# A change to a kernel

A Trainium2 kernel in Tile. Each change is traced through the code before it is run; then its result is given, and at the end why.

## The inputs

From the reference program:

~~~python
D_MODEL = 1024
BATCH = 1
SEQ = 1024
DEPTH = 1
D_MIX = D_MODEL
N_MIXERS = 4
GROUP_W = D_MIX // N_MIXERS
HEAD_DIM = 64
N_HEADS_GROUP = GROUP_W // HEAD_DIM
QK_SCALE = HEAD_DIM ** -0.5
POOL_WINDOWS = (2, 4, 8, 16)
POOL_CH = GROUP_W // len(POOL_WINDOWS)
MAX_WINDOW = 16
RWKV_DECAY_LORA = 64
RWKV_A_LORA = 64
RWKV_GATE_LORA = 128
RWKV_COLS = 3 * GROUP_W + RWKV_DECAY_LORA + RWKV_A_LORA + RWKV_GATE_LORA
RWKV_GN_EPS = 64e-5
GLA_GATE_LORA = 16
GLA_GATE_TAU = 16.0
GLA_COLS = 4 * GROUP_W + GLA_GATE_LORA
CHUNK = 64
D_IN = GROUP_W + 4 * GROUP_W + RWKV_COLS + GLA_COLS
D_FF = 2816
NORM_EPS = 1e-6
GATE_FLOOR = 1e-30
kernel_name = 'hymba_style_pool_hgrn2_rwkv7_gla_macaron'
_drawn_inputs = setup_inputs
def setup_inputs(seed: int = 0) -> dict:
    key = jax.random.key(seed)
    ks = jax.random.split(key, 32)
    f32 = jnp.float32
    L, D, G = DEPTH, D_MODEL, GROUP_W
    def dense(k, shape, fan_in):
        return jax.random.normal(k, shape, f32) * fan_in ** -0.5
    def gain(k, shape):
        return 1.0 + 0.1 * jax.random.normal(k, shape, f32)
    def small(k, shape, s):
        return s * jax.random.normal(k, shape, f32)
    return {
        'x': jax.random.normal(ks[0], (BATCH, SEQ, D), f32),
        'norm_ffn1': gain(ks[1], (L, D)),
        'ffn1_w_in': dense(ks[2], (L, D, 2 * D_FF), D),
        'ffn1_w_out': dense(ks[3], (L, D_FF, D), D_FF),
        'norm_mix': gain(ks[4], (L, D)),
        'w_in': dense(ks[5], (L, D, D_IN), D),
        'w_out': dense(ks[6], (L, D_MIX, D), D_MIX),
        'pool_w': dense(ks[7], (L, len(POOL_WINDOWS), POOL_CH, POOL_CH), POOL_CH),
        'pool_b': small(ks[8], (L, G), 0.01),
        'pool_scale': gain(ks[9], (L, G)),
        'hgrn_lb_logits': small(ks[10], (L, G), 0.5),
        'hgrn_norm': gain(ks[11], (L, G)),
        'rwkv_mu': jax.random.uniform(ks[12], (L, RWKV_COLS), f32),
        'rwkv_w0': jax.random.uniform(ks[13], (L, G), f32, -4.0, 0.0),
        'rwkv_w2': dense(ks[14], (L, RWKV_DECAY_LORA, G), RWKV_DECAY_LORA),
        'rwkv_a0': small(ks[15], (L, G), 0.5),
        'rwkv_a2': dense(ks[16], (L, RWKV_A_LORA, G), RWKV_A_LORA),
        'rwkv_g2': dense(ks[17], (L, RWKV_GATE_LORA, G), RWKV_GATE_LORA),
        'rwkv_k_k': 0.85 + small(ks[18], (L, G), 0.1),
        'rwkv_k_a': gain(ks[19], (L, G)),
        'rwkv_r_k': small(ks[20], (L, G), 0.1),
        'rwkv_ln_w': gain(ks[21], (L, G)),
        'rwkv_ln_b': small(ks[22], (L, G), 0.01),
        'gla_w2': dense(ks[23], (L, GLA_GATE_LORA, G), GLA_GATE_LORA),
        'gla_b': small(ks[24], (L, G), 0.5),
        'gla_norm': gain(ks[25], (L, G)),
        'norm_ffn2': gain(ks[26], (L, D)),
        'ffn2_w_in': dense(ks[27], (L, D, 2 * D_FF), D),
        'ffn2_w_out': dense(ks[28], (L, D_FF, D), D_FF),
        'norm_final': gain(ks[29], (D,)),
    }
def setup_inputs(seed=0):
    import zlib
    import numpy as np
    out = dict(_drawn_inputs(seed))
    spreads = {}
    factors = {'pool_b': 8.0, 'rwkv_w2': 2.848, 'rwkv_k_k': 29.744, 'rwkv_ln_b': 26.139}
    for name, (base, spread) in spreads.items():
        noise = np.random.default_rng([zlib.crc32(name.encode()), seed]).standard_normal(out[name].shape)
        drawn = base * np.exp(spread * noise) if base else spread * noise
        out[name] = __import__('jax').numpy.asarray(drawn.astype(out[name].dtype))
    for name, factor in factors.items():
        out[name] = (out[name] * factor).astype(out[name].dtype)
    return out
~~~

## The kernel

This version passes the check below. Parts that the changes do not touch are left out, as marked.

~~~python
import numpy as np
import concourse.bass as bass
import concourse.tile as tile
from concourse import mybir
from concourse.masks import make_identity
F32 = mybir.dt.float32
F32R = mybir.dt.float32r
U32 = mybir.dt.uint32
AF = mybir.ActivationFunctionType
ALU = mybir.AluOpType
AX = mybir.AxisListType
PSUM = bass.MemoryType.PSUM
DRAM = bass.MemoryType.DRAM
P = 128
D = 1024
T = 1024
H = 512
KT = D // P
DFF = 2816
FT = DFF // P
# ... lines 21 to 27 stand in the diff
LAT = dict(vt=1.0, prep=12.0, score=1.7, inv=24.0, m0=0.7, m1=0.8, m2=1.0, m3=1.0, m4=1.0, m5=1.0, ch1=0.8,
           ch2=0.9, ch3=1.1, gn=9.0, gn2=0.8, ga=3.0, fetch=4.0, hg=4.0, z=1.3, lv=1.0, kt=1.0, gs=2.8, go=6.0,
           pool=10.0, decay=2.9, rstd=1.5, consts=14.4, rs0=2.8, rs1=4.2)
C_HQ, C_HF, C_HI, C_HG = 256, 512, 768, 1024
# ... lines 32 to 36 left out
NV = sum(n for _, n in VEC)
GLA_LEVELS = (1, 2, 4, 8, 16, 32)
NCST = P + 64 * len(GLA_LEVELS) + 33
def const_table():
# ... lines 41 to 46 left out
    for i, m in enumerate(GLA_LEVELS):
# ... lines 48 to 56 left out
class PE:
    def __init__(self, tc):
        self.tc, self.nc, self.on, self.last, self.clk = tc, tc.nc, False, None, 0.0
    def _add(self, ins, us):
        if self.on:
            if self.last is not None:
                self.tc.add_manual_dep(ins.ins, self.last.ins.name,
# ... lines 64 to 74 left out
    def transpose(self, out, src, ident):
        n = 1
        for d in out.shape[1:]:
            n *= d
        return self._add(self.nc.tensor.transpose(out, src, ident), max(n * 0.85e-3, 0.03))
# ... lines 80 to 82 left out
class Trunk:
    def __init__(self, tc, ctx, A, out):
# ... lines 85 to 88 left out
        self.cp = ctx.enter_context(tc.tile_pool(name="const", bufs=1))
        self.wp = ctx.enter_context(tc.tile_pool(name="weights", bufs=2))
        self.xp = ctx.enter_context(tc.tile_pool(name="acts", bufs=16))
        self.mm = self.pg = self.px = ctx.enter_context(tc.tile_pool(name="ps", bufs=2, space=PSUM))
        self.flip = 0
        self.dp = ctx.enter_context(tc.tile_pool(name="dram", bufs=1, space=DRAM))
        cp = self.cp
        self.ident = cp.tile([P, P], F32, name="ident")
        make_identity(nc, self.ident)
# ... lines 98 to 107 left out
        nc.vector.memset(self.mhalf, -0.5)
    def wload(self, src, nk, c, splits=2):
        nc = self.nc
        raw = self.wp.tile([P, 1088], F32, name="wraw")
# ... lines 112 to 129 stand in the diff
    def acc3(self, out, pairs, more=False):
        for _ in self.steps3(out, pairs, more):
            pass
    def steps3(self, out, pairs, more=False):
        te = self.te
        n = len(pairs)
        kw = dict(skip_group_check=True) if more else {}
        for i, ((ah, al), (bh, bl)) in enumerate(pairs):
            te.matmul(out, lhsT=ah, rhs=bh, start=i == 0 and not more, stop=False, **kw)
# ... lines 139 to 141 left out
    def split(self, src, scale=None, t=None):
        nc = self.nc
        if t is None:
            t = self.xp.tile([P, 2 * H], F32R, name="xs", bufs=16)
        hi, lo = t[:, 0:H], t[:, H:2 * H]
        if scale is None:
            nc.scalar.copy(hi, src)
            nc.vector.tensor_tensor(lo, src, hi.bitcast(F32), op=ALU.subtract)
        else:
            nc.scalar.activation(hi, src, AF.Identity, scale=scale)
            nc.vector.scalar_tensor_tensor(lo, src, scale, hi.bitcast(F32), op0=ALU.mult, op1=ALU.subtract)
        return hi, lo
    def rtile(self, dt=F32):
        return self.xp.tile([P, 1024], dt, name="gr", bufs=7)
    def gtile(self, dt=F32):
        return self.xp.tile([P, 1024], dt, name="gg", bufs=1)
    def pairs(self):
# ... lines 159 to 174 left out
            t = wk.tile([P, H], F32, name="tmp")
# ... lines 176 to 178 left out
        for _ in self.rstd_steps(h):
            pass
    def rstd_steps(self, h):
        nc, te = self.nc, self.te
        ps = self.px.tile([P, H], F32, name="px")
# ... lines 184 to 190 left out
        pb = self.px.tile([P, H], F32, name="px")
# ... lines 192 to 194 left out
        rb = self.cp.tile([P, H], F32, name="rsb", bufs=2)
# ... lines 196 to 203 left out
    def load_x(self, wk, h, xin):
# ... lines 205 to 209 left out
        nc.vector.tensor_scalar(tok, ss, 1.0 / D, NORM_EPS, op0=ALU.mult, op1=ALU.add)
        nc.gpsimd.tensor_tensor(tok, tok, self.mhalf[:, 0:4], op=ALU.pow)
        pb = self.px.tile([P, H], F32, name="px")
        for j in range(4):
            te.matmul(pb[:, j * P:(j + 1) * P], lhsT=tok[:, j:j + 1].broadcast_to([P, P]), rhs=self.ident,
                      start=True, stop=True)
        rb = self.cp.tile([P, H], F32, name="rsb", bufs=2)
        nc.scalar.copy(rb, pb)
        xg = []
        for k in range(KT):
            ps = self.bank()
            for j in range(4):
                te.transpose(ps[:, j * P:(j + 1) * P], xin[j][:, k * P:(k + 1) * P], self.ident)
            t = wk.tile([P, H], F32, name="tmp")
            nc.vector.scalar_tensor_tensor(t, ps, self.v["g1"][:, k:k + 1], rb, op0=ALU.mult, op1=ALU.mult)
            if k % 2 == 0:
                r = wk.tile([P, 2 * H], F32, name="hx", bufs=3)
                self.xd[k // 2, h] = self.dp.tile([P, 2 * H], F32, name=f"xa{k // 2}_{h}")
            nc.scalar.copy(r[:, k % 2 * H:(k % 2 + 1) * H], ps)
            if k % 2:
                nc.sync.dma_start(self.xd[k // 2, h], r)
            xg.append(t)
        return xg
    def pair_weights(self, wk, w_in, p, off):
        wv = w_in.rearrange("(k p) f -> p k f", p=P)
        ra = self.wp.tile([P, 1088], F32, name="wraw")[:, :KT * P]
        rb = wk.tile([P, KT * P], F32, name="wrawb", bufs=2)
        for i, r in enumerate((ra, rb)):
            o = off + (2 * p + i) * P
            self.nc.sync.dma_start(r.rearrange("p (k c) -> p k c", c=P), wv[:, :, o:o + P])
        return ra, rb
    ORDER7 = (1, 2, 5, 7, 6, 3, 4)
    def left(self, wk, raw, corner=False):
# ... lines 243 to 268 stand in the diff
        b = {n: pool.tile([P, H], F32, name=n) for n, pool in
             (("mm", self.mm), ("pg", self.pg), ("px", self.px), ("pq", self.pq)) if n != "pg" or not corner}
        where = {1: "mm", 6: "mm", 2: "pg", 5: "px", 3: "px", 7: "pq", 4: "pq"}
        kept = {}
        if corner:
            kept[1] = self.tmp(wk)
            nc.sync.dma_start(kept[1], p1)
        def keep(n):
            kept[n] = self.tmp(wk)
            nc.scalar.copy(kept[n], b[where[n]])
        for n, w in zip(self.ORDER7[2 * corner:], self.left(wk, raw, corner)):
            ps = b[where[n]]
            self.acc3(ps, [(w[q], right[n][q]) for q in range(4)], more=n in (3, 4) or n == 6 and not corner)
            if n in (1, 5, 7) or n == 6 and not corner:
                keep(n)
            if n == 2:
                done(0, 0, ps, kept[1])
            elif n == 7:
                nc.gpsimd.tensor_tensor(kept[5], kept[5], kept[7], op=ALU.add)
                if corner:
                    nc.gpsimd.tensor_tensor(kept[5], kept[5], kept[1], op=ALU.add)
            elif n == 6:
                done(1, 1, ps, kept[5])
                if corner:
                    nc.vector.tensor_tensor(kept[1], ps, kept[1], op=ALU.add)
                    kept[6] = kept[1]
            elif n == 3:
                done(0, 1, ps, kept[6])
# ... lines 297 to 303 stand in the diff
            g = self.tmp(wk)
# ... lines 305 to 327 stand in the diff
            self.nc.sync.dma_start(d, x.bitcast(F32))
        put(1, b11)
        put(2, b21)
        t1 = self.sub(b12, b11, b11)
        put(5, t1)
        put(7, self.sub(b22, b12, b12))
        t2 = self.sub(b22, t1, t1)
        put(6, t2)
        put(3, b22)
        put(4, self.sub(b21, t2, t2))
    def put_h(self, u, f, h):
        self.hd[f, h] = self.dp.tile([P, H], F32, name=f"h{self.which}d{f}_{h}")
        self.nc.sync.dma_start(self.hd[f, h], u)
    def tmp(self, wk):
        if self.which == 1:
            return wk.tile([P, H], F32, name="tmp")
        if self.spare is None:
            self.turn = (self.turn + 1) % 8
            t = self.rtile() if self.turn else self.gtile()
            self.spare = t[:, H:2 * H]
            return t[:, 0:H]
        t, self.spare = self.spare, None
        return t
    def sub(self, x, y, out):
        self.nc.vector.tensor_tensor(out, x, y, op=ALU.subtract)
# ... lines 353 to 359 stand in the diff
        first.append(self.pair_weights(wk, w_in, 0, DFF))
        right = {n: [] for n in self.ORDER7}
        x0 = self.load_x(wk, 0, xin0)
        for k in range(KT):
            right[1 if k < 4 else 2].append(self.split(x0[k]))
        g, u = self.pair(wk, first, right, 0)
        for t in (g, g):
            next(t)
        x1 = self.load_x(wk, 1, xin1)
        for t in (u, u):
            next(t)
        T1 = [self.sub(x1[q], x0[q], x0[q]) for q in range(4)]
        right[5] = [self.split(t) for t in T1]
        next(g)
        next(u)
        T3 = [self.sub(x1[4 + q], x1[q], x1[q]) for q in range(4)]
        right[7] = [self.split(t) for t in T3]
        next(g)
        next(u)
        T2 = [self.sub(x1[4 + q], T1[q], T1[q]) for q in range(4)]
        right[6] = [self.split(t, t=self.rtile(F32R) if q < 3 else self.gtile(F32R)) for q, t in enumerate(T2)]
        next(g)
        next(u)
        right[3] = [self.split(x1[4 + q], t=self.rtile(F32R)) for q in range(4)]
        next(g)
        next(u)
        T4 = [self.sub(x0[4 + q], T2[q], T2[q]) for q in range(4)]
        right[4] = [self.split(t, t=wk.tile([P, 2 * H], F32R, name="xe", bufs=4)) for t in T4]
        for t in (g, u):
            for _ in t:
# ... lines 390 to 396 stand in the diff
        self.norm_new()
        for k in range(KT):
            for h in range(2):
                self.norm_tile(wk, gname, k, h)
    def norm_new(self):
        self.xs = [[None, None] for _ in range(KT)]
        self.rs, self.rt, self.sq = [None, None], [None, None], [None, None]
    def norm_tile(self, wk, gname, k, h):
        self.xs[k][h] = self.split(self.x[k, h], self.v[gname][:, k:k + 1])
# ... lines 406 to 412 stand in the diff
        raws = [self.pair_weights(wk, w_in, 0, o) for o in (0, DFF)]
        x0 = [self.x[k, 0] for k in range(KT)]
        x1 = [self.x[k, 1] for k in range(KT)]
        g, u = self.pair(wk, raws, right, 0, self.p1[0])
        def both():
            next(g)
            next(u)
# ... lines 420 to 424 left out
        right[5] = [self.split(t) for t in T1]
        both()
        for k in range(4, KT):
            norm(k)
        T3 = [self.sub(x1[4 + q], x1[q], x1[q]) for q in range(4)]
        right[7] = [self.split(t) for t in T3]
        both()
        T2 = [self.sub(x1[4 + q], T1[q], T1[q]) for q in range(4)]
        more = lambda: wk.tile([P, 2 * H], F32R, name="xe", bufs=12)
        right[6] = [self.split(t, t=more()) for t in T2]
        both()
        right[3] = [self.split(x1[4 + q], t=more()) for q in range(4)]
        both()
        T4 = [self.sub(x0[4 + q], T2[q], T2[q]) for q in range(4)]
        right[4] = [self.split(t, t=more()) for t in T4]
# ... lines 440 to 450 stand in the diff
        self.p1[p] = []
        got = []
        for o in (0, DFF):
            w = self.wload([(wv[:, :, o + 2 * p * P:o + (2 * p + 1) * P], 0, None)], KT, P)
            a, c = self.bank(), self.bank()
            self.acc3(a, [(w[q], self.right[1][q]) for q in range(4)])
            both = wk.tile([P, 2 * H], F32, name="hx", bufs=3)
            k1, t = both[:, 0:H], both[:, H:2 * H]
            nc.scalar.copy(k1, a)
            self.keep_p1(k1, p)
            self.acc3(c, [(w[4 + q], self.right[2][q]) for q in range(4)])
            nc.vector.tensor_tensor(t, c, k1, op=ALU.add)
            got.append(t)
        nc.scalar.activation(got[0], got[0], AF.Silu)
        nc.vector.tensor_tensor(got[1], got[1], got[0], op=ALU.mult)
        self.put_h(got[1], 2 * p, 0)
    def keep_p1(self, t, p):
# ... lines 468 to 521 stand in the diff
                    t = tmp()
                    nc.scalar.activation(t, ps, AF.Identity, scale=0.5)
                    return t
                def onto(t, ps):
# ... lines 526 to 546 stand in the diff
                        else:
# ... lines 548 to 554 stand in the diff
                    else:
# ... lines 556 to 602 stand in the diff
                es.append(wk.tile([P, 2 * H], F32, name="xe", bufs=12))
            return es[-1][:, q % 2 * H:(q % 2 + 1) * H]
        self.etile = etile
        spare = []
        def tmp():
            if not spare:
# ... lines 609 to 654 stand in the diff
        self.final_norm(wk, 7, acc[7])
    def final_sum(self, wk, tt, c, a):
        if c == 0:
            self.ss[tt] = wk.tile([P, 2], F32, name="fss", bufs=8)
        t = wk.tile([P, 2 * H], F32, name="hx", bufs=3)[:, 0:H]
        self.nc.scalar.activation(t, a, AF.Square, accum_out=self.ss[tt][:, c:c + 1])
    def final_norm(self, wk, tt, a):
        nc = self.nc
        ss = self.ss[tt]
        r = wk.tile([P, 1], F32, name="frs", bufs=2)
        nc.gpsimd.tensor_tensor(r, ss[:, 0:1], ss[:, 1:2], op=ALU.add)
# ... lines 666 to 673 stand in the diff
        A, tc, nc = self.A, self.tc, self.nc
        with tc.tile_pool(name="f1", bufs=16) as wk:
            with tc.tile_pool(name="pq", bufs=2, space=PSUM) as self.pq:
                self.ffn1_in(wk, A["ffn1_w_in"][0])
# ... lines 678 to 682 left out
        with tc.tile_pool(name="f2", bufs=2) as wk:
            with tc.tile_pool(name="pq", bufs=2, space=PSUM) as self.pq:
                self.ffn2_in(wk, A["ffn2_w_in"][0])
                self.ffn2_out(wk, A["ffn2_w_out"][0])
    def mixers(self):
        tc = self.tc
        with tc.tile_pool(name="mc", bufs=1) as mc, tc.tile_pool(name="mx", bufs=2) as mx, \
                tc.tile_pool(name="po", bufs=1, space=PSUM) as po, \
                tc.tile_pool(name="py", bufs=1, space=PSUM) as py:
            self.mc, self.mx, self.po, self.py = mc, mx, po, py
            self.spill()
            self.pd, self.stored, self.xe, self.xl, self.hd, self.p1, self.which = {}, {}, {}, {}, {}, {}, 2
            self.plan()
            self.weave()
            self.w_out()
    def weave(self):
        te = self.te
        te.on, te.last, te.clk = True, None, 0.0
        consts = self.mix_consts()
        next(consts)
        self.threads = [Thread(self.rstd_steps(0), LAT["rs0"]), Thread(self.rstd_steps(1), LAT["rs1"]), Thread(self.ysplit()), Thread(consts, LAT["consts"]), Thread(self.rwkv()), Thread(self.gates())]
        dense = self.dense_stream()
        while True:
# ... lines 706 to 714 left out
        te.on = False
    def step(self, t):
# ... lines 717 to 732 left out
        for i, (_, body) in enumerate(jobs):
# ... lines 734 to 736 left out
    def plan(self):
        nc, v, mx = self.nc, self.v, self.mx
        on = {}
# ... lines 740 to 743 left out
                s = mx.tile([P, 528], F32, name="raw", bufs=2)[:, :H]
# ... lines 745 to 748 left out
            s = mx.tile([P, 528], F32, name="raw", bufs=2)[:, :H]
# ... lines 750 to 758 left out
        def plain(key, c0, post=None, hs=(0, 1)):
# ... lines 760 to 866 left out
        self.xd = {}
# ... lines 868 to 881 left out
    def fetch(self, tag, *key, bufs=4):
        t = self.mx.tile([P, H], F32, name=tag, bufs=bufs)
        self.nc.sync.dma_start(t, self.pd[key])
        return t
# ... lines 886 to 890 left out
    def wtok(self, c0, ga):
# ... lines 892 to 894 left out
        for kh in range(2):
            ks = slice(kh * 4, kh * 4 + 4)
            src = [(wv[:, ks, c0:c0 + 256], 0, 256)]
# ... lines 898 to 902 left out
        ps = self.mm.tile([P, H], F32, name="mm")
        yield from self.steps3(ps, [(w[k], self.xs[k][h]) for k in range(KT)])
        return ps
    def dense_p(self, w, key, hs, post=None):
# ... lines 907 to 913 left out
    def dense_mixed(self, w, j, key, hs, post=None):
        nc = self.nc
        for h in hs:
            ps = yield from self.dense(w, h)
            raw = self.mx.tile([P, 528], F32, name="raw", bufs=2)
# ... lines 919 to 930 left out
    def dense_tok(self, w, key, ga, hs):
        nc, te = self.nc, self.te
        n = 256 + (16 if ga is not None else 0)
        for h in hs:
            v = [self.stile().rearrange("p (j c) -> p j c", j=4) for _ in range(2)]
            gt = self.mx.tile([P, 4, 16], F32, name="gat", bufs=2) if ga is not None else None
            for j in range(4):
# ... lines 938 to 940 left out
                for pr in range(2):
                    nc.scalar.activation(v[pr][:, j], ps[:, pr * P:(pr + 1) * P], AF.Identity,
                                         scale=self.rt[h][:, j:j + 1])
# ... lines 944 to 951 left out
        ps = self.px.tile([P, H], F32, name="px")
        for j in range(4):
            te.transpose(ps[0:16, j * P:(j + 1) * P], gt[:, j], self.ident)
        g = self.mx.tile([P, 528], F32, name="raw", bufs=2)
# ... lines 956 to 959 left out
            ps = self.px.tile([P, H], F32, name="px")
            te.matmul(ps, lhsT=self.glaw[0:16, pr * P:(pr + 1) * P], rhs=g[0:16, :H], start=True, stop=True)
            l = self.mx.tile([P, 528], F32, name="raw", bufs=2)[:, :H]
# ... lines 963 to 975 left out
    def rwkv_unit(self, pr, h):
# ... lines 977 to 985 left out
        ps = self.px.tile([P, H], F32, name="px")
        te.matmul(ps, lhsT=self.w2a2[0:64, cs], rhs=wa[0:64], start=True, stop=True)
        sg = self.ttile()
        nc.scalar.activation(sg[:, :H], ps, AF.Sigmoid, bias=col("w0"))
        ps = self.px.tile([P, H], F32, name="px")
        te.matmul(ps, lhsT=self.w2a2[64:128, cs], rhs=wa[64:128], start=True, stop=True)
# ... lines 992 to 1005 left out
        ps = self.px.tile([P, H], F32, name="px")
# ... lines 1007 to 1030 left out
        ps = self.px.tile([P, H], F32, name="px")
# ... lines 1032 to 1042 left out
        for c2 in range(4):
            ps = self.px.tile([P, 4, P], F32, name="px")
            hd = c2 // 2
# ... lines 1046 to 1062 left out
            ps = self.px.tile([P, 4, P], F32, name="px")
# ... lines 1064 to 1067 left out
        ps = self.px.tile([P, H], F32, name="px")
# ... lines 1069 to 1075 left out
        ps = self.py.tile([P, H], F32, name="py")
# ... lines 1077 to 1155 left out
        ps = self.px.tile([P, H], F32, name="px")
        te.matmul(ps, lhsT=self.g2[:, cs], rhs=xg, start=True, stop=True)
        nc.scalar.copy(t[:, :H], ps)
        yield LAT["gn2"]
        ps = self.px.tile([P, H], F32, name="px")
# ... lines 1161 to 1164 left out
    def inverse(self, Ak):
# ... lines 1166 to 1182 left out
        xd = self.dp.tile([64, 16, 16], F32, name="xd", bufs=2)
# ... lines 1184 to 1194 left out
            ps = self.px.tile([P, H], F32, name="px")
# ... lines 1196 to 1200 left out
        ps = self.px.tile([P, H], F32, name="px")
# ... lines 1202 to 1208 left out
        ps = self.px.tile([P, H], F32, name="px")
# ... lines 1210 to 1221 left out
        ps = self.px.tile([P, 16, 32], F32, name="px")
# ... lines 1223 to 1226 left out
        ps = self.px.tile([P, 16, 32], F32, name="px")
# ... lines 1228 to 1231 left out
        ps = self.px.tile([P, 16, 32], F32, name="px")
# ... lines 1233 to 1242 left out
    def attend(self, pr, h, q, k, la, V, S):
# ... lines 1244 to 1254 left out
        def queries(i):
            m, nb, qv, kv, cv = views(i)
# ... lines 1257 to 1267 left out
        ps = self.px.tile([P, H], F32, name="px")
# ... lines 1269 to 1274 left out
        for i, m in enumerate(levels):
            m, nb, qv, kv, cv = views(i)
# ... lines 1277 to 1291 left out
        ps = self.pg.tile([P, 4, P], F32, name="pg")
# ... lines 1293 to 1297 left out
        ps = self.pg.tile([P, H], F32, name="pg")
# ... lines 1299 to 1310 left out
        for hd in range(2):
# ... lines 1312 to 1337 left out
        ps = self.pg.tile([P, H], F32, name="pg")
        for j in range(4):
            te.transpose(ps[:, j * P:(j + 1) * P], o[:, j * P:(j + 1) * P], self.ident)
        nc.vector.tensor_tensor(gate, ps, gate, op=ALU.mult)
# ... lines 1342 to 1395 left out
    def dense_pool(self, wt, tl, hs):
        nc, mx = self.nc, self.mx
        for h in hs:
            ps = yield from self.dense(wt, h)
            raw = mx.tile([P, 528], F32, name="raw", bufs=2)
# ... lines 1401 to 1409 left out
            src, lo = raw, 0
            done = {}
            for ps_, sh in seq:
# ... lines 1413 to 1418 left out
                src = dst
# ... lines 1420 to 1432 left out
        ps = self.px.tile([P, H], F32, name="px")
        te.matmul(ps, lhsT=self.pw[:, tl], rhs=w, start=True, stop=True)
# ... lines 1435 to 1451 left out
    def wout_early(self, w, n):
# ... lines 1453 to 1457 left out
        x = self.mx.tile([P, 528], F32, name="raw", bufs=2)[:, :H]
        nc.sync.dma_start(x, self.xd[n // 2, 0][:, n % 2 * H:(n % 2 + 1) * H])
        ps = self.mm.tile([P, H], F32, name="mm")
        yield from self.steps3(ps, [(w[k], self.ys[k]) for k in self.ORDER])
        nc.vector.tensor_tensor(x, ps, x, op=ALU.add)
        self.xe[n] = self.dp.tile([P, H], F32, name=f"xe{n}")
# ... lines 1464 to 1474 left out
    def corner_sum(self, w, p):
        nc = self.nc
        t, b = [], []
        for o in (0, 4):
            b.append(self.mm.tile([P, H], F32, name="mm"))
# ... lines 1480 to 1482 left out
        for ps in b:
# ... lines 1484 to 1489 left out
        self.p1[p] = []
        t = yield from self.corner_sum(w, p)
        self.eg = self.mx.tile([P, 528], F32, name="raw", bufs=2)[:, :H]
# ... lines 1493 to 1497 left out
    def w_out(self):
# ... lines 1499 to 1505 left out
        self.right = {1: [], 2: []}
        self.sq[1] = None
        for n in range(KT):
# ... lines 1509 to 1513 left out
            self.acc3(ps, [(w[k], ys[k]) for k in self.ORDER])
            nc.vector.tensor_tensor(x, ps, x, op=ALU.add)
            self.xl[n] = self.dp.tile([P, H], F32, name=f"xl{n}")
            nc.sync.dma_start(self.xl[n], x)
# ... lines 1518 to 1526 left out
            self.right[1 + n // 4].append(self.split(x0))
        self.rstd(1)
def host_layout(inp):
    f = lambda n: np.ascontiguousarray(inp[n])
    col = lambda a: np.ascontiguousarray(np.asarray(a).reshape(-1, P).T)
    src = {"g1": "norm_ffn1", "gm": "norm_mix", "g2": "norm_ffn2", "mu": "rwkv_mu", "pool_b": "pool_b",
# ... lines 1533 to 1535 left out
    arr = {"vec": np.concatenate([col(inp[src[n]]) for n, _ in VEC], axis=1)}
    arr["cst"] = const_table()
    arr["msk"] = arr["cst"][:, P:P + 64 * len(GLA_LEVELS)].astype(np.int32).view(np.uint32)
    arr["norm_final"] = np.asarray(inp["norm_final"]).reshape(1, D)
    for n in ("x", "ffn1_w_in", "ffn1_w_out", "w_in", "w_out", "pool_w", "rwkv_w2", "rwkv_a2", "rwkv_g2",
              "rwkv_ln_w", "gla_w2", "ffn2_w_in", "ffn2_w_out"):
        arr[n] = f(n)
    return {k: np.ascontiguousarray(v) for k, v in arr.items()}
def kernel(**inputs):
    from contextlib import ExitStack
# ... lines 1546 to 1552 stand in the diff
        arrays[f"in_{n}"] = a
    out = nc.dram_tensor("out", (1, T, D), F32, kind="ExternalOutput").ap()
    with tile.TileContext(nc) as tc, ExitStack() as ctx:
        Trunk(tc, ctx, A, out).run()
    r = _run(nc, [arrays], core_ids=[0])
    return r.results[0]["out"]
~~~

## The check

Each version is built for the chip and then run in the instruction-level simulator with its race detector on. The run must end, and the outputs must be finite and agree with the reference within bounds. A version can fail by a data race, a semaphore race, a deadlock, NaN or inf, wrong values, a read of memory that it has not written, or a refusal by the build. The simulator fills memory that was never written with NaN and refuses most reads of bytes that still belong to an earlier tile. Tile gives a tile its slot at its first write; tiles of one tag take their slots in the order in which the code first writes them, while other ready work may be reordered; a deadlock over slots is found when the kernel is built. The race detector takes semaphore waits and drains, with what follows from them, as order. Queue order serves between TensorE's matmuls and transposes, except in the row-tile case below; on another engine it does not order a compute instruction's write after an earlier compute instruction's read, whatever the distance. It also counts as data races, when nothing orders them, two engines on one PSUM bank and 32-partition quadrant, reads included; two matmuls from different row tiles of one tiling mode into one bank and quadrant; and two Pool instructions in which different Q7 cores both read or both write the same 16 partitions, the cores being counted from each operand's start partition. A wait on an engine's compute instruction covers its earlier compute instructions. Most reads of SBUF or PSUM bytes last written under another tensor's name are refused, padding included.

## Change 1, to the kernel above

~~~diff
--- before.py
+++ after.py
@@ -21,7 +21,9 @@
 NORM_EPS = 1e-6
 GN_EPS = 64e-5
 GATE_FLOOR = 1e-30
-CORNERS, MORE, STRASSEN, URGENT = 4, 2, 9, 80
+CORNERS, MORE, URGENT = 4, 4, 80
+PLAIN = {1: FT // 2 - 1, 2: 0}
+ORDER2 = (0, 1, 8, 2, 3, 9, 4, 5, 6, 7, 10)
 RC = float(np.exp(-0.5))
 JOBS = ("wa rkv0 gv gqk0 gqk1 hi rkv1 hfq0 gg0 hfq1 gg1 xg hg0 hg1 pool0 pool1",
         "wa rkv0 gv gg0 gqk0 gqk1 rkv1 hfq0 hfq1 hi gg1 xg hg0 hg1 pool0 pool1")
@@ -112,18 +114,15 @@
         rv = raw[:, :nk * c].rearrange("p (k c) -> p k c", c=c)
         for ap, off, n in src:
             nc.sync.dma_start(rv[:, :, off:off + (n or c)], ap)
-        step = nk // splits
-        res = []
+        hi, lo = self.wtiles()
+        n = nk * c // splits
         for s in range(splits):
-            hi = self.wp.tile([P, 544], F32R, name="whi", bufs=4)
-            lo = self.wp.tile([P, 544], F32R, name="wlo", bufs=4)
-            sl = slice(s * step * c, (s + 1) * step * c)
-            n = step * c
-            nc.scalar.copy(hi[:, :n], raw[:, sl])
-            nc.vector.tensor_tensor(lo[:, :n], raw[:, sl], hi[:, :n].bitcast(F32), op=ALU.subtract)
-            for j in range(step):
-                res.append((hi[:, j * c:(j + 1) * c], lo[:, j * c:(j + 1) * c]))
-        return res
+            sl = slice(s * n, (s + 1) * n)
+            nc.scalar.copy(hi[:, sl], raw[:, sl])
+            nc.vector.tensor_tensor(lo[:, sl], raw[:, sl], hi[:, sl].bitcast(F32), op=ALU.subtract)
+        return [(hi[:, j * c:(j + 1) * c], lo[:, j * c:(j + 1) * c]) for j in range(nk)]
+    def wtiles(self):
+        return self.wp.tile([P, 1088], F32R, name="whi", bufs=2), self.wp.tile([P, 1088], F32R, name="wlo", bufs=2)
     def bank(self):
         self.flip ^= 1
         return self.mm.tile([P, H], F32, name="mm" if self.flip else "pg")
@@ -243,26 +242,24 @@
         nc = self.nc
         ra, rb = raw
         a11, a12, a21, a22 = ra[:, 0:H], ra[:, H:2 * H], rb[:, 0:H], rb[:, H:2 * H]
-        def add(x, y, op):
-            t = wk.tile([P, H], F32, name="wsum", bufs=3)
-            nc.vector.tensor_tensor(t, x, y, op=op)
-            return t
-        def halves(a):
-            hi = self.wp.tile([P, 544], F32R, name="whi", bufs=4)
-            lo = self.wp.tile([P, 544], F32R, name="wlo", bufs=4)
-            nc.scalar.copy(hi[:, :H], a)
-            nc.vector.tensor_tensor(lo[:, :H], a, hi[:, :H].bitcast(F32), op=ALU.subtract)
-            return [(hi[:, j * P:(j + 1) * P], lo[:, j * P:(j + 1) * P]) for j in range(4)]
+        def operands(a, n):
+            hi, lo = self.wtiles()
+            nc.scalar.copy(hi[:, :n * H], a)
+            nc.vector.tensor_tensor(lo[:, :n * H], a, hi[:, :n * H].bitcast(F32), op=ALU.subtract)
+            for o in range(0, n * H, H):
+                yield [(hi[:, o + j * P:o + (j + 1) * P], lo[:, o + j * P:o + (j + 1) * P]) for j in range(4)]
         if not corner:
-            yield halves(a11)
-            yield halves(a12)
-        s1 = add(a21, a22, ALU.add)
-        yield halves(s1)
-        s2 = add(s1, a11, ALU.subtract)
-        yield halves(add(a11, a21, ALU.subtract))
-        yield halves(s2)
-        yield halves(add(a12, s2, ALU.subtract))
-        yield halves(a22)
+            yield from operands(ra[:, 0:2 * H], 2)
+        s13 = wk.tile([P, 2 * H], F32, name="wsum", bufs=2)
+        s24 = wk.tile([P, 2 * H], F32, name="wsum", bufs=2)
+        s1, s3, s2, s4 = s13[:, 0:H], s13[:, H:2 * H], s24[:, 0:H], s24[:, H:2 * H]
+        nc.vector.tensor_tensor(s1, a21, a22, op=ALU.add)
+        nc.vector.tensor_tensor(s3, a11, a21, op=ALU.subtract)
+        yield from operands(s13, 2)
+        nc.vector.tensor_tensor(s2, s1, a11, op=ALU.subtract)
+        nc.vector.tensor_tensor(s4, a12, s2, op=ALU.subtract)
+        yield from operands(s24, 2)
+        yield from operands(rb[:, H:2 * H], 1)
     def seven(self, wk, raw, right, done, p1=None):
         nc = self.nc
         corner = p1 is not None
@@ -297,7 +294,7 @@
             elif n == 4:
                 done(1, 0, ps, kept[6])
             yield
-    def pair(self, wk, raws, right, p, p1=(None, None)):
+    def pair(self, wk, raws, right, p, p1=(None, None), keep=None):
         nc = self.nc
         gate, us = {}, {}
         def gated(i, h, ps, other):
@@ -305,23 +302,29 @@
             nc.vector.tensor_tensor(g, ps, other, op=ALU.add)
             nc.scalar.activation(g, g, AF.Silu)
             gate[i, h] = g
+        plain = p == PLAIN[self.which]
         def up(i, h, ps, other):
             u = us[i, h] = self.tmp(wk)
             nc.vector.tensor_tensor(u, ps, other, op=ALU.add)
             nc.vector.tensor_tensor(u, u, gate[i, h], op=ALU.mult)
-            if p >= STRASSEN:
+            if plain and keep is None:
                 self.put_h(u, 2 * p + i, h)
+            elif plain:
+                keep[i, h] = self.split(u)
         def ups():
-            if p1[0] is not None and p < STRASSEN:
+            if p1[0] is not None and not plain:
                 us[0, 0] = self.tmp(wk)
                 nc.sync.dma_start(us[0, 0], self.hd[2 * p, 0])
             yield from self.seven(wk, raws[1], right, up, p1[1])
-            if p < STRASSEN:
-                self.put_seven(wk, us, p)
+            if not plain:
+                self.put_seven(wk, us, p, keep)
         return self.seven(wk, raws[0], right, gated, p1[0]), ups()
-    def put_seven(self, wk, us, p):
+    def put_seven(self, wk, us, p, keep):
         b11, b12, b21, b22 = us[0, 0], us[0, 1], us[1, 0], us[1, 1]
         def put(n, t):
+            if keep is not None:
+                keep[p, n] = self.split(t)
+                return
             x = wk.tile([P, 2 * H], F32R, name="hx", bufs=3)
             self.split(t, t=x)
             d = self.hs[p, n] = self.dp.tile([P, 2 * H], F32, name=f"hs{self.which}_{p}_{n}")
@@ -353,7 +356,7 @@
         return out
     def ffn1_in(self, wk, w_in):
         nc = self.nc
-        self.xd, self.hd, self.hs, self.which = {}, {}, {}, 1
+        self.xd, self.hd, self.hs, self.kept, self.which = {}, {}, {}, {}, 1
         xin0 = self.fetch_x([wk.tile([P, D], F32, name="xe", bufs=4) for _ in range(4)], 0)
         first = [self.pair_weights(wk, w_in, 0, 0)]
         xin1 = self.fetch_x([self.rtile() for _ in range(4)], 1)
@@ -390,7 +393,7 @@
                 pass
         for p in range(1, FT // 2):
             raws = [self.pair_weights(wk, w_in, p, o) for o in (0, DFF)]
-            for t in self.pair(wk, raws, right, p):
+            for t in self.pair(wk, raws, right, p, keep=self.kept if p == PLAIN[1] else None):
                 for _ in t:
                     pass
     def norm_operands(self, wk, gname):
@@ -406,7 +409,7 @@
         self.sumsq_add(wk, h, self.x[k, h])
     def ffn2_in(self, wk, w_in):
         nc = self.nc
-        self.which, self.spare, self.turn, self.hs = 2, None, 0, {}
+        self.which, self.spare, self.turn, self.hs, self.kept = 2, None, 0, {}, {}
         right = self.right
         for p in range(CORNERS, CORNERS + MORE):
             self.corner(wk, w_in, p)
@@ -440,11 +443,19 @@
         for t in (g, u):
             for _ in t:
                 pass
-        for p in range(1, FT // 2):
+        for p in ORDER2[1:]:
             raws = [self.pair_weights(wk, w_in, p, o) for o in (0, DFF)]
-            for t in self.pair(wk, raws, right, p, self.p1.get(p, (None, None))):
-                for _ in t:
-                    pass
+            last = p == FT // 2 - 1
+            g, u = self.pair(wk, raws, right, p, self.p1.get(p, (None, None)), self.kept if last else None)
+            for _ in g:
+                pass
+            if last:
+                for n in self.ORDER7:
+                    t = self.xp.tile([P, 2 * H], F32R, name="xs", bufs=16)
+                    self.fetch_hs(t, p - 1, n)
+                    self.kept[p - 1, n] = (t[:, 0:H], t[:, H:2 * H])
+            for _ in u:
+                pass
     def corner(self, wk, w_in, p):
         nc = self.nc
         wv = w_in.rearrange("(k p) f -> p k f", p=P)
@@ -468,54 +479,66 @@
         d = self.dp.tile([P, H], F32, name=f"p1_{p}_{len(self.p1[p])}")
         self.nc.sync.dma_start(d, t)
         self.p1[p].append(d)
-    def out_seven(self, wk, w_out, slot, tmp):
+    def fetch_hs(self, t, p, n):
+        self.tc.keep_in_program_order(self.nc.sync.dma_start(t.bitcast(F32), self.hs[p, n]))
+    def ahead(self, slot, pairs):
+        hs = {}
+        def steps():
+            for n in self.ORDER7:
+                for r, p in enumerate(pairs):
+                    t = slot()
+                    self.fetch_hs(t, p, n)
+                    hs[n, r] = (t[:, 0:H], t[:, H:2 * H])
+                    yield
+        return hs, steps()
+    def out_seven(self, wk, w_out, slot, tmp, blocks, hs, early, before=None, after=None):
         nc = self.nc
         wo = w_out.rearrange("(f p) d -> p f d", p=P)
         E = [None] * 4
-        blocks = [(0, STRASSEN % 2)] if STRASSEN % 2 else []
-        blocks += [(b, 2) for b in range(STRASSEN % 2, STRASSEN, 2)]
-        def weights(b0, nb, q):
+        nb, n = 2, 2 * P
+        two = lambda t: t[:, :2 * n].rearrange("p (j r c) -> p j r c", j=2, c=P)
+        def fetch(b0, q):
             raw = self.wp.tile([P, 1088], F32, name="wraw")[:, :nb * 512]
-            nc.sync.dma_start(raw.rearrange("p (f c) -> p f c", c=256),
-                              wo[:, 2 * b0:2 * b0 + 2 * nb, q * 256:(q + 1) * 256])
+            self.tc.keep_in_program_order(nc.sync.dma_start(
+                raw.rearrange("p (f c) -> p f c", c=256), wo[:, 2 * b0:2 * b0 + 2 * nb, q * 256:(q + 1) * 256]))
+            return raw
+        def weights(raw):
             a = raw.rearrange("p (r j i c) -> p i j r c", j=2, i=2, c=P)
-            n = nb * P
-            two = lambda t: t[:, :2 * n].rearrange("p (j r c) -> p j r c", j=2, c=P)
-            def halves(src, m):
-                hi = self.wp.tile([P, 544], F32R, name="whi", bufs=4)
-                lo = self.wp.tile([P, 544], F32R, name="wlo", bufs=4)
-                v = lambda t: two(t) if m == 2 else two(t)[:, 0]
+            def halves(src, m, at, tiles):
+                hi, lo = [t[:, at:at + m * n] for t in tiles]
+                v = lambda t: t.rearrange("p (j r c) -> p j r c", j=m, c=P)
                 nc.scalar.copy(v(hi), src)
                 nc.vector.tensor_tensor(v(lo), src, v(hi).bitcast(F32), op=ALU.subtract)
                 return [[(hi[:, k * n + r * P:k * n + (r + 1) * P], lo[:, k * n + r * P:k * n + (r + 1) * P])
                          for r in range(nb)] for k in range(m)]
-            yield from halves(a[:, 0], 2)
-            s13 = wk.tile([P, H], F32, name="wsum", bufs=3)
-            s24 = wk.tile([P, H], F32, name="wsum", bufs=3)
+            tiles = self.wtiles()
+            yield from halves(a[:, 0], 2, 0, tiles)
+            s = wk.tile([P, 2 * H], F32, name="wsum", bufs=2)
+            s13, s24 = s[:, 0:H], s[:, H:2 * H]
             s1, s3, s2, s4 = two(s13)[:, 0], two(s13)[:, 1], two(s24)[:, 0], two(s24)[:, 1]
             nc.vector.tensor_tensor(s1, a[:, 1, 0], a[:, 1, 1], op=ALU.add)
             nc.vector.tensor_tensor(s3, a[:, 0, 0], a[:, 1, 0], op=ALU.subtract)
-            yield from halves(two(s13), 2)
+            yield from halves(two(s13), 2, 2 * n, tiles)
             nc.vector.tensor_tensor(s2, s1, a[:, 0, 0], op=ALU.subtract)
             nc.vector.tensor_tensor(s4, a[:, 0, 1], s2, op=ALU.subtract)
-            yield from halves(two(s24), 2)
-            yield from halves(a[:, 1, 1], 1)
-        i = 0
-        for b0, nb in blocks:
-            hs = {}
-            for n in self.ORDER7:
-                for r in range(nb):
-                    t = slot(i)
-                    i += 1
-                    nc.sync.dma_start(t.bitcast(F32), self.hs[b0 + r, n])
-                    hs[n, r] = (t[:, 0:H], t[:, H:2 * H])
-            if b0 == 0:
-                self.load_acc()
-            last = b0 + nb == STRASSEN
+            tiles = self.wtiles()
+            yield from halves(two(s24), 2, 0, tiles)
+            yield from halves(a[:, 1, 1:2], 1, 2 * n, tiles)
+        for i, b0 in enumerate(blocks):
+            last = i == len(blocks) - 1
+            nhs, load = ({}, iter(())) if last else self.ahead(slot, (blocks[i + 1], blocks[i + 1] + 1))
+            done = 0
             for q in range(4):
+                if i == 0 and before is not None:
+                    before(q)
+                raw = fetch(b0, q)
+                while done < (early * (q + 1) // 3 if q < 3 else 99):
+                    done += 1
+                    if next(load, self) is self:
+                        done = 99
                 na, nb_ = 2 * q, 2 * q + 1
                 x = self.x
-                b = {n: pool.tile([P, H], F32, name=n) for n, pool in
+                b = {n_: pool.tile([P, H], F32, name=n_) for n_, pool in
                      (("mm", self.mm), ("pg", self.pg), ("px", self.px), ("pq", self.pq))}
                 where = {1: "mm", 6: "mm", 2: "pg", 5: "px", 3: "px", 7: "pq", 4: "pq"}
                 def half(ps):
@@ -526,21 +549,21 @@
                     nc.vector.scalar_tensor_tensor(t, ps, 0.5, t, op0=ALU.mult, op1=ALU.add)
                 def plus(t, y, eng=nc.gpsimd):
                     eng.tensor_tensor(t, t, y, op=ALU.add)
-                for n, w in zip(self.ORDER7, weights(b0, nb, q)):
-                    ps = b[where[n]]
-                    self.acc3(ps, [(w[r], hs[n, r]) for r in range(nb)], more=n in (3, 4, 6))
-                    if n == 1:
+                for m, w in zip(self.ORDER7, weights(raw)):
+                    ps = b[where[m]]
+                    self.acc3(ps, [(w[r], hs[m, r]) for r in range(nb)], more=m in (3, 4, 6))
+                    if m == 1:
                         p1 = half(ps)
-                    elif n == 2:
+                    elif m == 2:
                         onto(x[na, 0], ps)
                         plus(x[na, 0], p1)
-                    elif n == 5:
+                    elif m == 5:
                         p5 = half(ps)
-                    elif n == 7:
+                    elif m == 7:
                         p7 = half(ps)
                         plus(p5, p7)
                         plus(x[nb_, 1], p5)
-                    elif n == 6:
+                    elif m == 6:
                         if E[q] is None:
                             E[q] = self.etile(wk, q)
                             nc.scalar.activation(E[q], ps, AF.Identity, scale=0.5)
@@ -548,7 +571,7 @@
                             onto(E[q], ps)
                         if last:
                             plus(x[nb_, 1], E[q])
-                    elif n == 3:
+                    elif m == 3:
                         onto(x[na, 1], ps)
                         if last:
                             plus(x[na, 1], E[q])
@@ -556,47 +579,51 @@
                         onto(x[nb_, 0], ps)
                         if last:
                             plus(x[nb_, 0], E[q], nc.vector)
+                    if last and q == 3 and after is not None:
+                        after(m)
+            hs = nhs
     def ffn1_out(self, wk, w_out):
-        nc = self.nc
+        nc, tc = self.nc, self.tc
         wo = w_out.rearrange("(f p) d -> p f d", p=P)
         self.x = self.pairs()
-        def load_acc():
-            for k2 in range(KT // 2):
-                for h in range(2):
-                    self.x[2 * k2, h]
-                    nc.sync.dma_start(self.x["t", k2, h], self.xd[k2, h])
-        self.load_acc = load_acc
         self.etile = lambda wk, q: wk.tile([P, H], F32, name="tmp")
-        def slot(i):
+        count = [0]
+        def slot():
+            i = count[0]
+            count[0] += 1
             if i % 14 < 11:
                 return self.xp.tile([P, 2 * H], F32R, name="xs", bufs=16)
             return wk.tile([P, 2 * H], F32R, name="xe", bufs=4)
-        self.out_seven(wk, w_out, slot, lambda: wk.tile([P, H], F32, name="tmp"))
-        def h_tile(f, h):
-            t = wk.tile([P, H], F32, name="tmp")
-            nc.sync.dma_start(t, self.hd[f, h])
-            return self.split(t)
-        b0, nb = 2 * STRASSEN, FT - 2 * STRASSEN
-        hs = [[h_tile(f, h) for h in range(2)] for f in range(b0, b0 + nb)]
+        f0 = 2 * PLAIN[1]
+        hs, load = self.ahead(slot, (0, 1))
+        def wraw(n):
+            raw = self.wp.tile([P, 1088], F32, name="wraw")[:, :512]
+            tc.keep_in_program_order(nc.sync.dma_start(raw.rearrange("p (f c) -> p f c", c=256),
+                                                       wo[:, f0:f0 + 2, n * P:(n + 2) * P]))
+            return raw
         for n in range(0, KT, 2):
-            w = self.wload([(wo[:, b0:b0 + nb, n * P:(n + 2) * P], 0, None)], nb, 256)
+            raw = wraw(n)
+            for h in range(2):
+                self.x[n, h]
+                tc.keep_in_program_order(nc.sync.dma_start(self.x["t", n // 2, h], self.xd[n // 2, h]))
+            for _ in range(4):
+                next(load, None)
+            hi, lo = self.wtiles()
+            nc.scalar.copy(hi[:, :512], raw)
+            nc.vector.tensor_tensor(lo[:, :512], raw, hi[:, :512].bitcast(F32), op=ALU.subtract)
             for c in range(2):
                 for h in range(2):
                     ps = self.bank()
-                    self.acc3(ps, [((w[f][0][:, c * P:(c + 1) * P], w[f][1][:, c * P:(c + 1) * P]), hs[f][h])
-                                   for f in range(nb)])
+                    o = lambda i: slice(i * 256 + c * P, i * 256 + (c + 1) * P)
+                    self.acc3(ps, [((hi[:, o(i)], lo[:, o(i)]), self.kept[i, h]) for i in range(2)])
                     x = self.x[n + c, h]
                     nc.vector.scalar_tensor_tensor(x, ps, 0.5, x, op0=ALU.mult, op1=ALU.add)
+        self.out_seven(wk, w_out, slot, lambda: wk.tile([P, H], F32, name="tmp"), (0, 2, 4, 6, 8), hs, 6)
     def ffn2_out(self, wk, w_out):
-        nc = self.nc
+        nc, tc = self.nc, self.tc
         wo = w_out.rearrange("(f p) d -> p f d", p=P)
         self.ss = {}
         self.x = self.pairs()
-        def load_acc():
-            for n in range(KT):
-                for h in range(2):
-                    nc.sync.dma_start(self.x[n, h], (self.xl if h else self.xe)[n])
-        self.load_acc = load_acc
         es = []
         def etile(wk, q):
             if q % 2 == 0:
@@ -609,46 +636,55 @@
                 t = wk.tile([P, 2 * H], F32, name="hx", bufs=3)
                 spare.extend((t[:, H:2 * H], t[:, 0:H]))
             return spare.pop()
-        def slot(i):
+        count = [0]
+        def slot():
+            i = count[0]
+            count[0] += 1
             if i % 14 < 9:
                 return self.xp.tile([P, 2 * H], F32R, name="xs", bufs=16)
             return wk.tile([P, 2 * H], F32R, name="xe", bufs=12)
-        self.out_seven(wk, w_out, slot, tmp)
-        gf = wk.tile([P, D], F32, name="xe", bufs=12)
+        def load_acc(q):
+            for n in (2 * q, 2 * q + 1):
+                for h in range(2):
+                    tc.keep_in_program_order(nc.sync.dma_start(self.x[n, h], (self.xl if h else self.xe)[n]))
+        acc = [[None, None] for _ in range(8)]
+        tiles = {}
+        def token_major(tt, c):
+            h, j = tt // 4, tt % 4
+            if c == 0:
+                tiles[tt] = wk.tile([P, D], F32, name="xe", bufs=12)
+            ps = self.px.tile([P, H], F32, name="px")
+            for k in range(4):
+                nc.tensor.transpose(ps[:, k * P:(k + 1) * P], self.x[c * 4 + k, h][:, j * P:(j + 1) * P], self.ident)
+            acc[tt][c] = tiles[tt][:, c * H:(c + 1) * H]
+            nc.scalar.copy(acc[tt][c], ps)
+        def after(m):
+            i = self.ORDER7.index(m)
+            token_major(i, 0)
+            if i == 6:
+                token_major(7, 0)
+        f0 = 2 * PLAIN[2]
+        p0 = FT // 2 - 2
+        hs = {(n, r): self.kept[p0 + r, n] for n in self.ORDER7 for r in range(2)}
+        self.out_seven(wk, w_out, slot, tmp, (p0, 1, 3, 5, 7), hs, 12, load_acc, after)
+        gf = wk.tile([P, D], F32, name="wrawb", bufs=2)
         nc.scalar.dma_start(gf, self.A["norm_final"].broadcast_to([P, D]))
         self.gf = gf
-        acc = [[None, None] for _ in range(8)]
-        def token_major(h):
-            for j in range(4):
-                tile_ = wk.tile([P, D], F32, name="xe", bufs=12)
-                for c in range(2):
-                    ps = self.px.tile([P, H], F32, name="px")
-                    for k in range(4):
-                        nc.tensor.transpose(ps[:, k * P:(k + 1) * P], self.x[c * 4 + k, h][:, j * P:(j + 1) * P],
-                                            self.ident)
-                    t = tile_[:, c * H:(c + 1) * H]
-                    nc.scalar.copy(t, ps)
-                    acc[h * 4 + j][c] = t
         def h_tile(f, h):
             t = tmp()
             nc.sync.dma_start(t, self.hd[f, h])
             return self.split(t)
-        def out_tile(tt, c, hs, w):
-            h, j = tt // 4, tt % 4
-            ps = self.bank()
-            self.acc3(ps, [((hs[f][h][0][:, j * P:(j + 1) * P], hs[f][h][1][:, j * P:(j + 1) * P]), w[f])
-                           for f in range(len(w))])
-            nc.vector.scalar_tensor_tensor(acc[tt][c], ps, 0.5, acc[tt][c], op0=ALU.mult, op1=ALU.add)
-        b0, nb = 2 * STRASSEN, FT - 2 * STRASSEN
-        hs = [[h_tile(f, h) for h in range(2)] for f in range(b0, b0 + nb)]
-        token_major(0)
-        token_major(1)
+        hp = [[h_tile(f, h) for h in range(2)] for f in (f0, f0 + 1)]
         for c in range(2):
-            w = []
-            for f in range(0, nb, 2):
-                w += self.wload([(wo[:, b0 + f:b0 + f + 2, c * H:(c + 1) * H], 0, None)], 2, H)
+            w = self.wload([(wo[:, f0:f0 + 2, c * H:(c + 1) * H], 0, None)], 2, H, 1)
             for tt in range(8):
-                out_tile(tt, c, hs, w)
+                h, j = tt // 4, tt % 4
+                if c == 0:
+                    token_major(tt, 1)
+                ps = self.bank()
+                self.acc3(ps, [((hp[f][h][0][:, j * P:(j + 1) * P], hp[f][h][1][:, j * P:(j + 1) * P]), w[f])
+                               for f in range(2)])
+                nc.vector.scalar_tensor_tensor(acc[tt][c], ps, 0.5, acc[tt][c], op0=ALU.mult, op1=ALU.add)
                 self.final_sum(wk, tt, c, acc[tt][c])
                 if c == 1 and tt > 0:
                     self.final_norm(wk, tt - 1, acc[tt - 1])
@@ -666,8 +702,13 @@
         nc.gpsimd.tensor_scalar(r, r, 1.0 / D, NORM_EPS, op0=ALU.mult, op1=ALU.add)
         nc.gpsimd.tensor_tensor(r, r, self.mhalf[:, 0:1], op=ALU.pow)
         for c in range(2):
-            fin = nc.vector.scalar_tensor_tensor(a[c], a[c], r, self.gf[:, c * H:(c + 1) * H], op0=ALU.mult, op1=ALU.mult)
-            self.tc.keep_in_program_order(fin)
+            g = self.gf[:, c * H:(c + 1) * H]
+            if c == 0 or tt == 7:
+                self.tc.keep_in_program_order(
+                    nc.vector.scalar_tensor_tensor(a[c], a[c], r, g, op0=ALU.mult, op1=ALU.mult))
+            else:
+                nc.scalar.activation(a[c], a[c], AF.Identity, scale=r)
+                nc.gpsimd.tensor_tensor(a[c], a[c], g, op=ALU.mult)
             eng = nc.sync if c == 0 else nc.scalar
             eng.dma_start(self.out[0, tt * P:(tt + 1) * P, c * H:(c + 1) * H], a[c])
     def run(self, mix=True):
@@ -1546,7 +1587,7 @@
     import concourse.bacc as _bacc
     from concourse.bass_utils import run_bass_kernel_spmd as _run
     arr = host_layout({k: np.asarray(v) for k, v in inputs.items()})
-    nc = _bacc.Bacc("TRN2", target_bir_lowering=False, num_devices=1)
+    nc = _bacc.Bacc("TRN2", target_bir_lowering=False, num_devices=1, dynamic_dma_scratch_size=8192)
     A, arrays = {}, {}
     for n, a in arr.items():
         A[n] = nc.dram_tensor(f"in_{n}", a.shape, mybir.dt.from_np(a.dtype), kind="ExternalInput").ap()
~~~

### Trace

1. Hunks in order.
- Constants: `MORE` 2→4, `STRASSEN` removed, `PLAIN = {1: 10, 2: 0}`, `ORDER2`.
- `wload`, `wtiles`: "whi" and "wlo" become [128,1088] × 2 slots each.
- `left`: operands split in pairs; "wsum" becomes [128,1024] × 2.
- `pair`, `put_seven`, `ffn1_in`: `keep` holds splits in "xs" (16 slots); FFN1 keeps pair 10.
- `ffn2_in`: `ORDER2`; pair 9 is fetched and pair 10 is kept, both in "xs".
- `out_seven`, `ahead`: prefetch of the next block; `before` and `after` hooks.
- `ffn1_out`: plain pair first. `ffn2_out`: `after` calls `token_major`, which takes "px" tiles; `gf` moves to "wrawb".
- `final_norm`: half 1 moves to ScalarE and GpSimd. `Bacc`: scratch 8192.

2. Space. "whi" was 4×2176 = 8704 B and is now 2×4352 = 8704 B; "wlo" is the same. "wsum" grows from 6144 to 8192 B in each FFN pool. The SBUF page of the Trainium skill gives the descriptor scratch as 16 KiB, so 8192 frees 8 KiB against 2 KiB of growth.

3. `left`. Yield order: a11, a12, s1, s3, s2, s4, a22. The removed code yielded a11, a12, s1, a11−a21, s2, a12−s2, a22, which is identical. `g` and `u` interleave over two whi slots: g takes one tile for n=1,2, u takes the other. g's third step needs its first tile back, and both readers are already issued. For "wsum": g writes s13; u writes s13; g, at n=6, must write s24, a third tile. Can a slot free? g's s13 is read by `s2 = s1 - a11`, the very instruction that first writes g's s24. u's s13 is read by u's `s2`, which first writes u's s24. This needs the loop with real order.

4. The interleave in `ffn1_in`, pair 0, `corner` False. `for t in (g, g): next(t)` runs n=1,2; `(u, u)` the same. `next(g)` at n=5: tiles s13g and s24g are declared, and s13g is first written (slot A). `next(u)` at n=5: s13u is first written (slot B). n=7 for both: the second yield of `operands(s13, 2)`, no new tile. `next(g)` at n=6: `nc.vector.tensor_tensor(s2, s1, a11, op=ALU.subtract)` writes s24g and reads s13g.
- A slot is given at first write, so s24g held nothing at its `tile()` call.
- Order of first writes in the code: s13g, s13u, s24g, s24u. With `bufs=2` the first two fill the tag.
- s13g is released only after all its accessors, among them g's `s2` instruction, which waits for a slot for s24g.
- s13u is released only after u's `s2` instruction, which waits for a slot for s24u, written after s24g.
- Neither slot frees: a cycle over "wsum" slots.

5. Does the passing code's count agree? It had `bufs=3` with single sums. g n=5: s1g. u n=5: s1u. g n=7: s2g (third slot, reads s1g, which then frees once its split is done), then s3g takes that slot. u n=7: s2u takes s3g's slot after its split, then s3u takes s1u's. The third slot broke the cycle there; the new code removes it while doubling the tile size.

6. Could Tile reorder out of it? Same-tag tiles are first written in code order, so s13u is written before s24g on every schedule. Is there another pool holding "wsum"? Both generators come from `self.pair(wk, first, right, 0)` with one `wk`, pool "f1"; the explicit `bufs=2` in `wk.tile([P, 2 * H], F32, name="wsum", bufs=2)` sets the count. Both tiles carry `name="wsum"`, so they share the tag. The printed lines of `seven` show one `yield` per n, after `zip` has pulled one item from `left`, which confirms the positions used in step 4.

7. `ffn2_in`, pair 0, corner. `zip(self.ORDER7[2:], left(corner=True))` with `both()` five times: n=5 writes s13g, then s13u; n=7; n=6 writes s24g. The same cycle recurs in pool "f2". Pairs p≥1 run `g` to the end before `u`: s13, s24, then the next s13 after the first is released, which fits two slots.

8. "xs" in `ffn1_out`. Right operands 1, 2, 5, 7 hold 16 slots through FFN1. In pair 10 `keep[i, h] = self.split(u)` first runs in `ups` at n=2, after the last read of right[1], which frees four slots; four keeps follow. Then 14 prefetches take 11 "xs" and 3 "xe": 4+11 = 15. `early` 6: counts 2, 4, 6 at q=0,1,2; the keeps are released by then, so 11+5 = 16 fits five, and the sixth needs a slot freed only at q=3. At q=2 `6*3//3 = 6`, so six "xs" loads (i=14..19) meet 11 live: 17 tiles. The sixth DMA is kept in program order ahead of q=3's `fetch`, which the q=3 matmuls need before any slot frees. In block 0 this is a second possible cycle; what `keep_in_program_order` enforces is not printed.

9. `ffn2_in` last pair: 7 fetches into "xs" before `u` runs, with right 1, 2, 5, 7 holding 16. Pair 10 is no corner (corners are 0..7), so `u` still reads them; fetches get slots as n=1, 2 finish, and `put_seven` adds 7: 14 in all. `self.hs[9, n]` is written earlier, since 9 precedes 10 in `ORDER2`. `u`'s `hx` traffic is gone with `keep`, so no sync DMA of `u` visibly queues behind the fetches; `raws` were issued before them.

10. Coverage. FFN1: plain pair 10 plus blocks 0,2,4,6,8 cover pairs 0..9. FFN2: blocks 9,1,3,5,7 cover 1..10, plain pair 0 reads `hd[0..1, h]`; `hd[0,0]` comes from the left-out corner code. `after` at q=3 transposes k=0..3, final since q=1. "px" has 2 slots: `b["px"]` holds one, the transposes rotate through the other.

11. `final_norm`. ScalarE `scale=r` is a [128,1] fp32 SBUF pointer; GpSimd reads SBUF only, both operands from partition 0. Legal operands.

12. Weighing. The "wsum" cycle of steps 4 to 6 follows from printed lines and holds on every schedule, in the first pair of FFN1; it ranks above the possible "xs" cycle of step 8, which is of the same kind. A deadlock over slots is found at the build, so the forecast is a deadlock before any simulation.

Verdict before the run: it deadlocks (chance of passing: 4 in 100).

### Result

The version deadlocked.

~~~text
DeadlockException: Deadlock detected!
Tile wraw_701 (needed by I-703, InstDMACopy from kernel.py::238) is waiting for a slot of tag 'wraw' (without tag= or offset=, a tile's tag is its name) of pool 'weights' (bufs=2); all of that tag's slots are held by wraw_106, wraw_94.
Tile wrawb_702 (needed by I-704, InstDMACopy from kernel.py::238) is waiting for a slot of tag 'wrawb' (without tag= or offset=, a tile's tag is its name) of pool 'f1' (bufs=2); all of that tag's slots are held by wrawb_107, wrawb_95.
Tile wsum_415 (needed by I-520, InstTensorTensor from kernel.py::259) is waiting for a slot of tag 'wsum' (without tag= or offset=, a tile's tag is its name) of pool 'f1' (bufs=2); all of that tag's slots are held by wsum_414, wsum_436.
If the tiles on a line above must be live at the same time, raise bufs= for their tag or give some of them another tag.
  line 1596, in kernel: with tile.TileContext(nc) as tc, ExitStack() as ctx:
~~~

## Trying a fix

Step 4 found it: wsum_415 is g's s24, first written by I-520; wsum_414 and wsum_436 are g's and u's s13. The wraw and wrawb lines follow. A third "wsum" slot is needed. Step 8's "xs" overrun, larger in `ffn2_out` (14 kept, 9 fetched), can be removed with ring-ordered slots.

~~~diff
--- before.py
+++ after.py
@@ -251,6 +251,6 @@
         if not corner:
             yield from operands(ra[:, 0:2 * H], 2)
-        s13 = wk.tile([P, 2 * H], F32, name="wsum", bufs=2)
-        s24 = wk.tile([P, 2 * H], F32, name="wsum", bufs=2)
+        s13 = wk.tile([P, 2 * H], F32, name="wsum", bufs=3)
+        s24 = wk.tile([P, 2 * H], F32, name="wsum", bufs=3)
         s1, s3, s2, s4 = s13[:, 0:H], s13[:, H:2 * H], s24[:, 0:H], s24[:, H:2 * H]
         nc.vector.tensor_tensor(s1, a21, a22, op=ALU.add)
@@ -514,5 +514,5 @@
             tiles = self.wtiles()
             yield from halves(a[:, 0], 2, 0, tiles)
-            s = wk.tile([P, 2 * H], F32, name="wsum", bufs=2)
+            s = wk.tile([P, 2 * H], F32, name="wsum", bufs=3)
             s13, s24 = s[:, 0:H], s[:, H:2 * H]
             s1, s3, s2, s4 = two(s13)[:, 0], two(s13)[:, 1], two(s24)[:, 0], two(s24)[:, 1]
@@ -588,9 +588,9 @@
         self.x = self.pairs()
         self.etile = lambda wk, q: wk.tile([P, H], F32, name="tmp")
-        count = [0]
+        count = [4]
         def slot():
             i = count[0]
             count[0] += 1
-            if i % 14 < 11:
+            if i % 20 < 16:
                 return self.xp.tile([P, 2 * H], F32R, name="xs", bufs=16)
             return wk.tile([P, 2 * H], F32R, name="xe", bufs=4)
@@ -637,9 +637,9 @@
                 spare.extend((t[:, H:2 * H], t[:, 0:H]))
             return spare.pop()
-        count = [0]
+        count = [14]
         def slot():
             i = count[0]
             count[0] += 1
-            if i % 14 < 9:
+            if i % 26 < 16:
                 return self.xp.tile([P, 2 * H], F32R, name="xs", bufs=16)
             return wk.tile([P, 2 * H], F32R, name="xe", bufs=12)
~~~

With three slots g's s24 is written, s13g frees and serves u's s24. "wsum" then takes 12288 B, 6144 above the passing kernel, inside the 8192 B that the smaller scratch frees. The rings hold 20 tiles (14 + 6) and 26 (14 + 12), leaving two "xe" slots for `etile`. Risks: the unprinted `keep_in_program_order`, and faults in the rewritten tail that the deadlock hid. Chance of passing: 70 in 100.

The patched version passed the check.

The run confirms the patch as a whole on the check; it was not run on a chip. It cures the slot cycle: the writer of g's `s24` gets a slot while g's `s13` is still live. The reindexed `slot` hunks were never tested alone, so it is not proven that the old counts deadlocked. The patch takes 4096 B more per partition in each FFN pool than the failed version did, and it keeps the prefetch depth.

## Why change 1 failed

The rule, from the check's description of Tile: a tile gets its slot at its first write, and tiles of one tag are first written in code order. An instruction that reads an old tile of a tag and first writes a new one therefore needs both live at once. With `bufs=2`, `u`'s live `s13` held the slot that `g`'s `s24` needed beside `g`'s `s13`. The alternation of `g` and `u` also stands in the kernel before the change, where `bufs=3` on "wsum" protected it.

On a chip. The build stops while the instructions are being ordered, so no program exists and nothing reaches a chip.

The trace in hindsight. Step 4 decided it, with steps 5 and 6 behind it. Step 7 is false in one count: the printed lines call `both()` four times, for n=5, 7, 6 and 3, and n=4 runs in the closing loop over `(g, u)`; the cycle at n=6 does not depend on it. Step 8's counts hold: 11 live "xs" tiles and six loads make 17 against 16, with the sixth load ahead of q=3's `fetch(b0, q)`. Step 8 stops at FFN1; in `ffn2_out` block 0 holds 14 kept "xs" tiles and the 12 early loads asked for 9 more, 23 against 16. Whether either deadlocks rests on the unprinted `keep_in_program_order`. The build stopped before showing it, and the patched version removes both counts, so the runs neither confirm nor exclude it. Step 10 rested on left-out corner code.

To carry over. When a change lowers `bufs` of a tag or makes its tiles live longer, above all where generators that share the tag are stepped alternately, list the first writes in code order and count the tiles live when one instruction reads an old tile of the tag and first writes a new one. Count prefetched tiles per tag as well, not only in total.
